# A change to a kernel

A Trainium2 kernel in raw Bass. Each change is traced through the code before it is run; then its result is given, and at the end why.

## The inputs

From the reference program:

~~~python
D_MODEL = 1024
BATCH = 1
SEQ = 512
DEPTH = 1
CTX_LEN = 256
GRID_W = 64
EPS = 1e-6
DN_HEADS = 8
DN_DK = 128
DN_DV = 128
DN_QK = DN_HEADS * DN_DK
DN_V = DN_HEADS * DN_DV
DN_CONV = 3
DN_CHUNK = 64
ATTN_HEADS = 8
ATTN_KV_HEADS = 2
ATTN_GROUP = ATTN_HEADS // ATTN_KV_HEADS
ATTN_DH = 128
ATTN_Q = ATTN_HEADS * ATTN_DH
ATTN_KV = ATTN_KV_HEADS * ATTN_DH
Q_BLOCK = 128
ROPE_THETA = 10000.0
ROPE_FREQS = ATTN_DH // 4
FFN_HIDDEN = 2816
FFN_RES_WEIGHT = 0.5
N_MOD = 9
IN_SIZES = (2 * DN_QK + DN_V, DN_V, 4 * DN_HEADS, ATTN_Q, 2 * ATTN_KV, 2 * D_MODEL)
IN_W = 2 * DN_QK + DN_V + DN_V + 4 * DN_HEADS + ATTN_Q + 2 * ATTN_KV + 2 * D_MODEL
kernel_name = 'hybrid_deltanet_gqa_macaron_prefix_block'
_drawn_inputs = setup_inputs
def setup_inputs(seed: int = 0) -> dict:
    key = jax.random.key(seed)
    ks = jax.random.split(key, 28)
    f32 = jnp.float32
    def nrm(i, shape, std):
        return std * jax.random.normal(ks[i], shape, f32)
    def gain(i, shape):
        return 1.0 + 0.1 * jax.random.normal(ks[i], shape, f32)
    dt = jnp.exp(jax.random.uniform(ks[15], (DEPTH, 2, DN_HEADS), f32, math.log(1e-3), math.log(1e-1)))
    return {
        'x': nrm(0, (BATCH, SEQ, D_MODEL), 1.0),
        'c': nrm(1, (BATCH, D_MODEL), 1.0),
        'ctx': nrm(2, (BATCH, CTX_LEN, D_MODEL), 1.0),
        'c_ctx': nrm(3, (D_MODEL,), 1.0),
        'w_mod': nrm(4, (DEPTH, D_MODEL, N_MOD * D_MODEL), 0.5 * D_MODEL ** -0.5),
        'b_mod': nrm(5, (DEPTH, N_MOD * D_MODEL), 0.01),
        'ffn1_pre': gain(6, (DEPTH, D_MODEL)),
        'ffn1_post': gain(7, (DEPTH, D_MODEL)),
        'ffn1_w_gu': nrm(8, (DEPTH, D_MODEL, 2 * FFN_HIDDEN), D_MODEL ** -0.5),
        'ffn1_w_down': nrm(9, (DEPTH, FFN_HIDDEN, D_MODEL), FFN_HIDDEN ** -0.5),
        'mix_pre': gain(10, (DEPTH, D_MODEL)),
        'mix_post': gain(11, (DEPTH, D_MODEL)),
        'w_in': nrm(12, (DEPTH, D_MODEL, IN_W), D_MODEL ** -0.5),
        'dn_conv': nrm(13, (DEPTH, DN_CONV, 2 * DN_QK + DN_V), DN_CONV ** -0.5),
        'dn_a_log': jnp.log(jax.random.uniform(ks[14], (DEPTH, 2, DN_HEADS), f32, 1.0, 16.0)),
        'dn_dt_bias': dt + jnp.log(-jnp.expm1(-dt)),
        'dn_out_norm': gain(16, (DEPTH, DN_DV)),
        'w_dn_out': nrm(17, (DEPTH, DN_V, D_MODEL), DN_V ** -0.5),
        'attn_q_norm': gain(18, (DEPTH, ATTN_DH)),
        'attn_k_norm': gain(19, (DEPTH, ATTN_DH)),
        'w_attn_out': nrm(20, (DEPTH, ATTN_Q, D_MODEL), ATTN_Q ** -0.5),
        'w_out': nrm(21, (DEPTH, D_MODEL, D_MODEL), D_MODEL ** -0.5),
        'ffn2_pre': gain(22, (DEPTH, D_MODEL)),
        'ffn2_post': gain(23, (DEPTH, D_MODEL)),
        'ffn2_w_gu': nrm(24, (DEPTH, D_MODEL, 2 * FFN_HIDDEN), D_MODEL ** -0.5),
        'ffn2_w_down': nrm(25, (DEPTH, FFN_HIDDEN, D_MODEL), FFN_HIDDEN ** -0.5),
    }
def setup_inputs(seed=0):
    import zlib
    import numpy as np
    out = dict(_drawn_inputs(seed))
    spreads = {}
    factors = {'b_mod': 3.823,
     'ffn1_post': 3.426,
     'attn_q_norm': 8.0,
     'attn_k_norm': 8.0,
     'ffn2_pre': 2.87,
     'ffn2_post': 3.91,
     'dn_out_norm': 3.493}
    for name, (base, spread) in spreads.items():
        noise = np.random.default_rng([zlib.crc32(name.encode()), seed]).standard_normal(out[name].shape)
        drawn = base * np.exp(spread * noise) if base else spread * noise
        out[name] = jnp.asarray(drawn.astype(out[name].dtype))
    for name, factor in factors.items():
        out[name] = (out[name] * factor).astype(out[name].dtype)
    return out
~~~

## The kernel

This version passes the check below. Parts that the changes do not touch are left out, as marked.

~~~python
import numpy as np
import concourse.bass as bass
from concourse import mybir
from concourse.alu_op_type import AluOpType as ALU
from contextlib import ExitStack
ACT = mybir.ActivationFunctionType
AX = mybir.AxisListType
F32 = mybir.dt.float32
F32R = mybir.dt.float32r
BF16 = mybir.dt.bfloat16
I32 = mybir.dt.int32
P = 128
D = 1024
KT = D // P
CTX, SEQ = 256, 512
T = CTX + SEQ
NC_CTX, NC_X = CTX // P, SEQ // P
NCH = NC_CTX + NC_X
EPS = 1e-6
H = 8
# ... lines 21 to 77 left out
def build(nc, W, WMOD, XT, VEC, CONV, CA, CB, OUT, XS, GR):
    ctx = ExitStack()
    with ctx:
# ... lines 81 to 99 left out
        ident, ones, tri_le, tri_ge, swap = (ca[:, i, :] for i in range(5))
# ... lines 101 to 155 left out
        o_dn = at("o_dn", 116, [H, SEQ])
# ... lines 157 to 161 left out
        d_qu = at("d_qu", 148, [2, 4, P])
# ... lines 163 to 166 left out
        d_s = [at(f"d_s{i}", 156 + 3 * i, [NCH, P]) for i in range(2)]
        d_w = at("d_w", 162, [3, 4, P])
        d_vn = at("d_vn", 150, [2, 2, P])
        d_os = at("d_os", 202.25, [SEQ])
# ... lines 171 to 180 left out
        d_o = at("d_o", 204.25, [SEQ])
# ... lines 182 to 211 left out
        ps = ctx.enter_context(nc.psum_tensor("ps", [P, 8, 512], F32))
        S = {}
        def s(name):
            if name not in S:
                S[name] = sem(name)
            return S[name]
        w_loaded = [s(f"w_loaded{i}") for i in range(RING)]
        wmod_loaded = [s(f"wmod_loaded{i}") for i in range(2)]
        psum_read = [s(f"psum_read{i}") for i in range(2)]
        segs_all = [(0, CTX, 0), (CTX, T, 1)]
        segs_x = [(CTX, T, 1)]
        segs_even = [(0, T // 2, 0), (T // 2, T, 1)]
# ... lines 224 to 229 stand in the diff
        def weights(b):
            kept = None
            if isinstance(b.n, int) and B_LAST1 <= b.n < B_QKV:
                kept = (b.n - B_LAST1) % KT - 2
                if 0 <= kept < 4:
                    rows = slice(2 * kept, 2 * kept + 2)
                    return [h[:, rows, CTX:CTX + 3 * P].rearrange("p a (b n) -> p a b n", n=P) for h in (h_hi, h_lo)]
# ... lines 237 to 265 left out
        def xhalf(h):
            return slice(HALF * h, HALF * h + HALF)
# ... lines 268 to 295 left out
        def _(sp):
# ... lines 297 to 313 left out
            def load(n, slot):
                sp.wait_ge(s("w_split"), n - RING + 1)
                sp.dma_start(raw[:, slot], Wv[bass.ds(n, 1)].rearrange("b p k n -> p (b k) n"))\
# ... lines 317 to 322 left out
            for h in range(2):
                for k in range(0, KT, 2):
                    sp.wait_ge(s("x_new"), X_AT["f"] + KT * h + k + 2)
                    sp.dma_start(OUT.rearrange("(k p) t -> p k t", p=P)[:, k:k + 2, xhalf(h)], X2[:, k:k + 2, xhalf(h)])\
# ... lines 327 to 329 left out
        def _(g):
# ... lines 331 to 334 left out
            g.sem_inc(s("head_done"), 1)
# ... lines 336 to 340 left out
            def next_unit(it, u, n):
                g.dma_start(w_mod[:, u], Mv[bass.ds(it * 2 + (n + u), 1)].rearrange("b p k n -> p (b k) n")).then_inc(wmod_loaded[u], 16)
# ... lines 343 to 356 left out
            def rows_load(h):
                g.dma_start(g_row[:].rearrange("p d c n -> p (d c n)"),
                            GR[bass.ds(h, 1)].rearrange("b r n -> b (r n)").to_broadcast([P, 2 * NCH * P])).then_inc(s("d_row"), 16)
# ... lines 360 to 389 left out
            def head(h, final):
# ... lines 391 to 396 left out
                def level(lv, c0=0, c1=NCH):
                    g.tensor_tensor(d_s[lv % 2][:, c0:c1], d_l[:, 0, c0:c1],
                                    off_mask[:, lv, :].unsqueeze(1).to_broadcast([P, c1 - c0, P]),
                                    ALU.mult).then_inc(s("lvl"), 1)
                g.wait_ge(s("t_first"), h * 3 + 3)
                for lv in (1, 2):
                    for gr in range(3):
                        level(lv, 2 * gr, 2 * gr + 2)
# ... lines 405 to 415 left out
                def keys(d):
                    g.wait_ge(s("d_tokc"), h * 2 + 2)
                    g.tensor_tensor(d_kd[:, d], d_ktok[:], bc(hc[:, G_KD + 6 * d:G_KD + 6 * d + 6]),
                                    ALU.mult).then_inc(s("d_kd"), 1)
                for lv in range(3, LEVELS):
                    g.wait_ge(s("sv_q"), h * 18 + 3 * (lv - 2))
                    level(lv)
                    if lv == 3:
                        queries(0)
                    if lv == 4:
                        next_low()
                    if lv == 5:
# ... lines 428 to 451 left out
        def _(a):
            zero, one, eps, eps_q = (small[:, i:i + 1] for i in range(4))
            def split(b):
                src, hi, lo = split_views(b)
                a.wait_ge(w_loaded[b.raw], (b.load + 1) * 16)
                a.activation(hi, src, ACT.Copy).then_inc(s("w_hi"), 1)
# ... lines 458 to 472 left out
            def rstd():
# ... lines 474 to 478 left out
                a.activation(n_rs[:], n_rs[:], ACT.Exp, scale=-0.5).then_inc(s("rstd"), 1)
            def mod_row(i):
# ... lines 481 to 483 left out
                a.activation(m0_row[0:2, i % 2, :], ps[0:2, 6 + i % 2, 0:2 * P], ACT.Copy).then_inc(s("mod_rowc"), 1)
            def norm_tile(k):
# ... lines 486 to 494 left out
                a.activation(h_hi[:, k], n_t2[:, k % 2], ACT.Copy).then_inc(s("h_rounded"), 1)
# ... lines 496 to 519 left out
            def ffn1_rstd(of, h):
# ... lines 521 to 530 left out
                a.activation(rs, rs, ACT.Exp, scale=-0.5).then_inc(s("rstd"), 1)
# ... lines 532 to 537 left out
            def mix_tile(h, k):
# ... lines 539 to 545 left out
                a.activation(h_hi[:, k, part(h)], c_u[:, k % 2], ACT.Copy).then_inc(s("h_rounded"), 1)
# ... lines 547 to 583 left out
            def y_rstd(q, h):
# ... lines 585 to 587 left out
                a.activation(z_ys[:], ps[:, 4 + h, 0:HALF], ACT.Ln, bias=eps, scale=1.0 / D).then_inc(s("ln_ready"), 1)
                a.wait_ge(s("ln_ready"), RS_AT[q, h] + 1)
                a.activation(z_ys[:], z_ys[:], ACT.Exp, scale=-0.5).then_inc(s("rstd"), 1)
            def x_square(h, k):
# ... lines 592 to 595 left out
                a.activation(z_sq[:, k % 2], X2[:, k, xhalf(h)], ACT.Square).then_inc(s("sq_ready"), 1)
            def x_rstd(h):
# ... lines 598 to 600 left out
                a.activation(z_xs[:], ps[:, 6 + h, 0:HALF], ACT.Ln, bias=eps, scale=1.0 / D).then_inc(s("ln_ready"), 1)
                a.wait_ge(s("ln_ready"), RS_AT["x", h] + 1)
                a.activation(z_xs[:], z_xs[:], ACT.Exp, scale=-0.5).then_inc(s("rstd"), 1)
            def h_tile(h, k):
# ... lines 605 to 611 left out
                a.activation(f_hi[:, k, xhalf(h)], z_u[:, k % 4], ACT.Copy).then_inc(s("h_rounded"), 1)
# ... lines 613 to 627 left out
            def ffn(i, b0, seg_list):
                lo = seg_list[0][0]
                for kind, b, n, c, hid in ffn_parts(b0):
# ... lines 631 to 634 left out
                    def up(it):
                        first = i and c == 0 and isinstance(it, int)
                        for j in range(4):
# ... lines 638 to 648 left out
                            else:
                                a.wait_ge(psum_read[blk.pair], blk.turn + 2)
                                p_ = it * 2 + j // 2
                                a.activation(cols(g_hi, g2_hi, i, bass.ds(p_, 1), lo, T), gt[:, lo:T], ACT.Copy).then_inc(s("g_rounded"), 1)
# ... lines 653 to 676 left out
            def item_take(i):
# ... lines 678 to 680 left out
                for l, h_, sg_ in (segs_x if w < T else segs_all if i == 0 else segs_even):
                    o_ = l - (T - w)
                    last = a.activation(i_raw[i % 2][:, o_:o_ + h_ - l], out_bank(blk, (l, h_, sg_)), ACT.Copy)
# ... lines 684 to 686 left out
            def item_rstd(i):
                w = item_width(i)
                a.wait_ge(s("at_ss"), i + 1)
                if w == T:
                    a.activation(i_rs[i % 2][:, 0:CTX], ps[:, 4, 0:CTX], ACT.Ln, bias=eps, scale=1.0 / DH)
                    a.activation(i_rs[i % 2][:, CTX:T], ps[:, 5, 0:SEQ], ACT.Ln, bias=eps, scale=1.0 / DH).then_inc(s("at_ln"), 1)
                else:
                    a.activation(i_rs[i % 2][:, 0:w], ps[:, 4 + i % 2, 0:SEQ], ACT.Ln, bias=eps, scale=1.0 / DH)\
                     .then_inc(s("at_ln"), 1)
                a.wait_ge(s("at_ln"), i + 1)
                a.activation(i_rs[i % 2][:, 0:w], i_rs[i % 2][:, 0:w], ACT.Exp, scale=-0.5).then_inc(s("at_rs"), 1)
            def item_hi(i):
# ... lines 699 to 701 left out
                if i < HKV:
                    a.activation(k_hi[:, i, 0:CTX], a_kc[:, i], ACT.Copy)
                    a.activation(k_hi[:, i, CTX:T], a_t1[:], ACT.Copy).then_inc(s("at_hi"), 1)
                else:
                    a.activation(q_hi[:, i - HKV], a_t1[:], ACT.Copy).then_inc(s("at_hi"), 1)
            def gates_take():
# ... lines 708 to 710 left out
                a.activation(bt[0:16, 0, :], ba[0:16, :], ACT.Exp, scale=-1.0).then_inc(s("ba_e"), 1)
                a.activation(small[32:48, 8:9], vec[32:48, V_ALOG:V_ALOG + 1], ACT.Exp).then_inc(s("ba_e"), 1)
            def gates_softplus():
                a.wait_ge(s("ba_abs"), 2)
                a.activation(bt[32:48, 0, :], bt[32:48, 0, :], ACT.Exp, scale=-1.0).then_inc(s("ba_e"), 1)
                a.wait_ge(s("ba_e"), 3)
                a.activation(bt[32:48, 0, :], bt[32:48, 0, :], ACT.Ln, bias=one[32:48]).then_inc(s("ba_e"), 1)
            def gates_exp():
                a.wait_ge(s("ba_gc"), 1)
                a.activation(bgt[:, 1, :], bgt[:, 0, :], ACT.Exp).then_inc(s("ba_x"), 1)
                a.wait_ge(s("ba_gt"), 1)
                for d in range(2):
                    a.activation(gall[:, :, G_DCY + 6 * d:G_DCY + 6 * d + 6],
                                 ps[:, 6, 384:480].rearrange("p (c e h) -> p e h c", c=NCH, e=2)[:, d], ACT.Exp)\
                     .then_inc(s("ba_x"), 1)
                a.activation(bgt[:, 2, :], bgt[:, 2, :], ACT.Exp).then_inc(s("ba_x"), 1)
# ... lines 727 to 748 left out
            def value_tokens(j):
                a.wait_ge(s("at_vt"), j + 1)
                a.activation(a_v[:, :, j, :].rearrange("p (b c) n -> p b c n", b=2),
                             ps[:, 2 * j:2 * j + 2, 0:384].rearrange("p b (c n) -> p b c n", c=3), ACT.Copy).then_inc(s("at_vc"), 1)
            def evac_pt(i):
                a.wait_ge(s("at_tr"), i + 1)
                t = i % 4
                a.activation(a_pt[i // 4 % 2][:, :, P * t:P * t + P].rearrange("p (b c) n -> p b c n", b=2),
                             ps[:, 0:2, 0:384].rearrange("p b (c n) -> p b c n", c=3), ACT.Copy)\
                 .then_inc(s("at_pt"), 1)
            def out_head(n):
                a.wait_ge(s("at_pv"), n + 1)
                a.activation(o_at[:, n, :], ps[:, 2 + n % 2, 0:SEQ], ACT.Copy).then_inc(s("o_at"), 1)
            for i in range(4 * H):
                t = i % 4
                a.wait_ge(s("at_max"), i + 1)
                a.activation(a_p[:, i % 2, :].rearrange("p (b n) -> p b n", b=2),
                             ps[:, 4 + 2 * (i % 2):6 + 2 * (i % 2), 0:384],
                             ACT.Exp, bias=a_m[:, 1, t:t + 1], scale=DH ** -0.5,
# ... lines 768 to 779 left out
            def take(b):
# ... lines 781 to 783 left out
                a.activation(d_up[:, 1:CTX + 1], ps[:, 2 * b.pair, 0:CTX], ACT.Copy)
                a.activation(d_up[:, CTX + 3:m + 3], ps[:, 2 * b.pair, CTX:m], ACT.Copy)
                a.activation(d_up[:, m + 3:T + 3], ps[:, 2 * b.pair + 1, 0:T - m], ACT.Copy).then_inc(psum_read[b.pair], 1)
            def round_attention(k0, k1):
                for k in range(k0, k1):
                    a.activation(oat_hi[:, k], o_at[:, k], ACT.Copy).then_inc(s("o_rounded"), 1)
            def take_first(b):
                a.wait_ge(s("gemm_done"), b.n + 1)
                a.wait_ge(s("conv"), b.it * 3 + 3)
                a.activation(d_up[:, CTX + 3:T + 3], bank(b, 1), ACT.Copy).then_inc(psum_read[b.pair], 1)
            def split_part(b, k0, k1):
                if k0 == 0:
                    a.wait_ge(w_loaded[b.raw], (b.load + 1) * 16)
                x = a.activation(weights(b)[0][:, k0:k1], raw[:, b.raw, k0:k1], ACT.Copy)
                if k1 == KT:
                    x.then_inc(s("w_hi"), 1)
            def decay(h):
                a.wait_ge(s("d_sgn"), h + 1)
                a.activation(d_t[:], d_t[:], ACT.Exp).then_inc(s("d_e1"), 1)
            def out_round(h):
                a.wait_ge(s("od_add"), h + 1)
                a.activation(od_hi[:], d_os[:], ACT.Copy).then_inc(s("od_hi"), 1)
# ... lines 806 to 817 left out
            def dn_head(h, final):
# ... lines 819 to 821 left out
                for d in range(2):
                    a.activation(d_qd[:, d], g_row[:, d, NC_CTX:], ACT.Exp).then_inc(s("d_qe"), 1)
                a.wait_ge(s("d_tok"), h * 2 + 1)
                for c in range(NCH):
                    x = a.activation(d_qu[:, c // 4, c % 4], ps[:, (2, 7)[c // 3], P * (c % 3):P * (c % 3) + P], ACT.Square,
                                     accum_out=k_sum[:, 0, c:c + 1])
                x.then_inc(s("k_ss"), 1)
                a.activation(d_ktok[:, 0:3].rearrange("p c n -> p (c n)"), ps[:, 2, 0:384], ACT.Copy)
                a.activation(d_ktok[:, 3:6].rearrange("p c n -> p (c n)"), ps[:, 7, 0:384], ACT.Copy).then_inc(s("d_tokc"), 1)
                a.wait_ge(s("k_ss"), h + 1)
                a.activation(k_sum[:, 1], k_sum[:, 0], ACT.Ln, bias=eps).then_inc(s("d_ln"), 1)
                a.wait_ge(s("d_ln"), h * 2 + 1)
                a.activation(k_sum[:, 2], k_sum[:, 1], ACT.Exp, scale=-1.0)
                a.activation(k_sum[:, 3], k_sum[:, 1], ACT.Exp, scale=-0.5).then_inc(s("k_rs"), 1)
# ... lines 836 to 843 left out
                a.activation(d_vtok[:].rearrange("p (b c) n -> p b (c n)", b=2), ps[:, 0:2, 0:384], ACT.Copy).then_inc(s("d_tokc"), 1)
                if not final:
                    a.wait_ge(s("d_eb1"), h + 1)
                    a.activation(hn[:], gall[:, bass.ds(h + 1, 1), :].rearrange("p a n -> p (a n)"), ACT.Copy).then_inc(s("hc"), 1)
# ... lines 848 to 852 left out
                def scaled(c):
                    x = a.activation(d_l[:, 1, c], d_vtok[:, c], ACT.Identity, scale=k_by[:, 0, NCH + c:NCH + c + 1])
                    if c == NCH - 1:
                        x.then_inc(s("d_vb"), 1)
                a.wait_ge(s("d_tokc"), h * 2 + 2)
                a.wait_ge(s("k_by"), h + 1)
# ... lines 859 to 865 stand in the diff
                    if i in (7, 9, 11):
                        split_part(Blk(B_DN, h, 6), (i - 7) // 2 * 3, min((i - 7) // 2 * 3 + 3, KT))
                    if i == 13:
                        a.activation(d_q2[:], d_c[:, 0, CTX + 2:], ACT.Square).then_inc(s("d_q2"), 1)
                for t in range(NCH):
                    for d in range(2):
                        a.wait_ge(s("sc_t"), h * 12 + 2 * t + d + 1)
                        a.activation(d_vn[:, d, t % 2], ps[:, 4 + d, P:2 * P], ACT.Copy, scale=-1.0 if t else 1.0).then_inc(s("sc_n"), 1)
# ... lines 874 to 877 left out
                a.activation(d_os[:], d_o[:], ACT.Square).then_inc(s("od_sq"), 1)
                if final:
                    a.preload_act_table_set(LOG_SET)
                    out_round(h)
                    round_attention(0, 6)
                else:
# ... lines 884 to 893 stand in the diff
            a.wait_ge(s("gemm_done"), first[0].n + 1)
            a.activation(d_up[:, CTX + 3:T + 3], bank(first[0], 1), ACT.Copy).then_inc(psum_read[first[0].pair], 1)
            split(first[0].ahead(2))
            decay(0)
            take(first[1])
            activate(0, first[1].ahead(2), False)
# ... lines 900 to 903 left out
            def merged(it):
                a.wait_ge(s("merged"), it + 1)
                a.activation(m_hi[:, bass.ds(it, 1), :].rearrange("p a n -> p (a n)"), m_b[:], ACT.Copy).then_inc(s("m_rounded"), 1)
# ... lines 907 to 910 left out
            a.wait_ge(s("head_done"), H + 1)
            for k in range(H):
                a.activation(odn_hi[:, k], o_dn[:, k], ACT.Copy).then_inc(s("o_rounded"), 1)
# ... lines 914 to 926 left out
            def out_read(i):
# ... lines 928 to 930 left out
                a.activation(Y2[:, i % KT, xhalf(i // KT)], bank(blk, 1)[:, 0:HALF], ACT.Copy).then_inc(psum_read[blk.pair], 1)
# ... lines 932 to 978 left out
        def _(v):
# ... lines 980 to 986 left out
            def mod_unit(it, u0, j, c0):
                u, slot = u0 + j, j % 2
                v.wait_ge(wmod_loaded[slot], (it * 2 + (u // 2 + 1)) * 16)
                for c in range(c0, 2):
# ... lines 991 to 993 left out
                    v.scalar_tensor_tensor(ps[:, 4 + 2 * way:6 + 2 * way, :].rearrange("p b n -> p (b n)"),
                                               w_mod[:, slot].rearrange("p k n -> p (k n)"), 1.0, sil_row[c][:], ALU.mult, ALU.mult,
                                               accum_out=m_col[:, bass.ds(it * 4 + u, 1), c:c + 1].rearrange("p a b -> p (a b)")).then_inc(s("mod_pass"), 1)
# ... lines 997 to 1078 left out
            def y_scale(q, h, k):
# ... lines 1080 to 1084 left out
                v.tensor_tensor(z_y[:, k % 4], Y2[:, k, xhalf(h)], z_ys[:], ALU.mult).then_inc(s("yn"), 1)
# ... lines 1086 to 1093 left out
            def n_scale(h, k):
# ... lines 1095 to 1100 left out
                v.tensor_tensor(z_t[:, k % 4], X2[:, k, xhalf(h)], z_xs[:], ALU.mult).then_inc(s("nrm_ready"), 1)
            def h_low(h, k):
# ... lines 1103 to 1107 left out
                v.tensor_tensor(f_lo[:, k, xhalf(h)], z_u[:, k % 4], f_hi[:, k, xhalf(h)].bitcast(F32), ALU.subtract).then_inc(s("h_ready"), 1)
# ... lines 1109 to 1124 left out
            def ffn(i, b0, seg_list, mod_from=None):
# ... lines 1126 to 1129 left out
                for kind, b, n, c, hid in ffn_parts(b0):
# ... lines 1131 to 1134 left out
                    def up(it, b=b, c=c, hid=hid, u0=u0):
                        first = i and c == 0 and isinstance(it, int)
                        for j in range(4):
# ... lines 1138 to 1143 left out
                            else:
# ... lines 1145 to 1159 left out
                                v.tensor_tensor(cols(g_lo, g2_lo, i, bass.ds(p_, 1), lo, T), gt[:, lo:T],
                                                cols(g_hi, g2_hi, i, bass.ds(p_, 1), lo, T).bitcast(F32), ALU.subtract).then_inc(s("g_ready"), 1)
# ... lines 1162 to 1209 left out
            def modulation(k):
                if k in MOD0_DVE:
                    i = MOD0_DVE.index(k)
                    v.wait_ge(s("mod0_pass"), 4 * i + 4)
                    shift, scale = m0_col[:, i, 0], m0_col[:, i, 1]
                else:
                    i = MOD0_PE.index(k)
                    v.wait_ge(s("mod_mm"), i + 1)
                    shift, scale = ps[:, 4 + i % 2, 0:2], ps[:, 4 + i % 2, 2:4]
                v.tensor_scalar(mod[:, k, :], shift, vec[:, V_BMOD + k:V_BMOD + k + 1], None, ALU.add)
                v.scalar_tensor_tensor(drv[:, 0, k, :], scale, small[:, 16 + k:17 + k],
# ... lines 1221 to 1387 left out
            def conv_tap(h, j, i):
                lo = CTX + 2 if j == 0 else 0
                n = T + 2 - lo
                c = d_c[:, j, lo:]
                tap = hn[:, 3 * j + i:3 * j + i + 1]
                if i == 0:
                    v.tensor_scalar(c, d_up[:, lo:lo + n], tap, None, ALU.mult).then_inc(s("tap"), 1)
                    return
# ... lines 1396 to 1408 stand in the diff
                step(b[2])
                v.wait_ge(s("d_tri"), h + 1)
                v.tensor_tensor(d_t[:, 0], d_t[:, 0], bc(hc[:, G_BETA:G_BETA + 6]), ALU.mult).then_inc(s("d_eb0"), 1)
                v.wait_ge(s("d_eb0"), h + 1)
                v.wait_ge(s("d_eb1"), h + 1)
                v.sem_inc(s("d_halves"), 1)
# ... lines 1415 to 1429 left out
                def first_factor(gr):
                    v.wait_ge(s("t_set"), h * 3 + gr + 1)
                    v.tensor_tensor(d_kd[:, 0, 2 * gr:2 * gr + 2], d_x[:, 2 * gr:2 * gr + 2],
                                    tri_pair[:, 0, 1].unsqueeze(1).to_broadcast([P, 2, P]), ALU.mult).then_inc(s("t_first"), 1)
                for gr in range(3):
                    if gr == 2:
                        first_factor(0)
                        first_factor(1)
                    v.wait_ge(s("d_l"), h * 3 + gr + 1)
                    x = d_x[:, 2 * gr:2 * gr + 2]
                    v.tensor_tensor(x, d_l[:, 0, 2 * gr:2 * gr + 2], off_mask[:, 0, :].unsqueeze(1).to_broadcast([P, 2, P]),
                                    ALU.mult).then_inc(s("t_off"), 1)
                    v.wait_ge(s("t_off"), h * 3 + gr + 1)
                    v.tensor_tensor(x, x, ident.unsqueeze(1).to_broadcast([P, 2, P]), ALU.add).then_inc(s("t_set"), 1)
                def masked(i):
                    lv, gr = i // 3 + 1, i % 3
                    v.wait_ge(s("sv_t"), h * 21 + (i + 1))
                    v.tensor_tensor(d_w[:, gr].rearrange("p (m c) n -> p m c n", m=2),
                                    ps[:, TRB[gr], 0:2 * P].rearrange("p (c n) -> p c n", c=2).unsqueeze(1).to_broadcast([P, 2, 2, P]),
                                    tri_pair[:, lv - 1].unsqueeze(2).to_broadcast([P, 2, 2, P]), ALU.mult).then_inc(s("sv_w"), 1)
                first_factor(2)
                def first_masked(gr):
                    v.wait_ge(s("sv_t"), h * 21 + gr + 1)
                    v.tensor_tensor(d_w[:, gr, 2:4], ps[:, TRB[gr], 0:2 * P].rearrange("p (c n) -> p c n", c=2),
# ... lines 1454 to 1460 left out
                                        ps[:, 6, 2 * P * x:2 * P * x + 2 * P], ALU.mult)
                    if x == 1:
                        y.then_inc(s("d_am"), 1)
                for gr in range(3):
                    first_masked(gr)
                for i in range(3, 18):
# ... lines 1467 to 1474 stand in the diff
                                    ps[:, TRB[gr], 0:2 * P].rearrange("p (c n) -> p c n", c=2).unsqueeze(1).to_broadcast([P, 2, 2, P]),
                                    tri2.unsqueeze(2).to_broadcast([P, 2, 2, P]), ALU.mult).then_inc(s("sv_r"), 1)
                if not final:
                    v.wait_ge(s("d_qd"), h * 2 + 2)
                def value_low():
                    v.wait_ge(psum_read[Blk(B_DN, h, 4).pair], Blk(B_DN, h, 4).turn + 2)
# ... lines 1481 to 1494 left out
                            v.scalar_tensor_tensor(d_st[:, d], d_st[:, d], hc[:, G_DCY + 6 * d + c:G_DCY + 6 * d + c + 1],
                                                   ps[:, 4 + d, 2 * P:3 * P], ALU.mult, ALU.add).then_inc(s("sc_st"), 1)
                v.wait_ge(s("d_vb"), h * 2 + 2)
                v.wait_ge(s("d_q2"), h + 1)
                for t in range(NCH):
                    if t:
# ... lines 1501 to 1506 stand in the diff
                if not final:
                    v.wait_ge(s("sc_v"), h * 10 + 10)
                    tables(h + 1)
                v.wait_ge(s("sc_o"), h * 8 + 8)
                v.tensor_copy(d_o[:], ps[:, 6, :]).then_inc(s("od_copy"), 1)
                if not final:
# ... lines 1513 to 1516 left out
                v.scalar_tensor_tensor(d_os[:], d_q2[:], EPS * DH * DH, d_os[:], ALU.mult, ALU.add).then_inc(s("od_add"), 1)
# ... lines 1518 to 1520 left out
                v.tensor_tensor(od_lo[:], d_os[:], od_hi[:].bitcast(F32), ALU.subtract).then_inc(s("od_lo"), 1)
                if not final:
                    conv_tap(h + 1, 1, 2)
                    step(nk)
                if final:
                    split_attention(0, 6)
# ... lines 1527 to 1534 stand in the diff
            step(Blk(B_DN, 0, 0))
            conv(0, 0, Blk(B_DN, 0, 0))
            conv(0, 1, Blk(B_DN, 0, 1))
            step(Blk(B_DN, 0, 1))
            dn_head(0, True, False)
# ... lines 1540 to 1547 left out
            def merged(it):
# ... lines 1549 to 1551 left out
                v.tensor_tensor(m_lo[:, bass.ds(it, 1), :].rearrange("p a n -> p (a n)"), m_b[:],
                                m_hi[:, bass.ds(it, 1), :].rearrange("p a n -> p (a n)").bitcast(F32), ALU.subtract)\
# ... lines 1554 to 1556 left out
            for k in range(H):
                v.wait_ge(s("o_rounded"), H + k + 1)
                v.tensor_tensor(odn_lo[:, k], o_dn[:, k], odn_hi[:, k].bitcast(F32), ALU.subtract).then_inc(s("o_split"), 1)
# ... lines 1560 to 1608 left out
        def _(pe):
            def mm(out, lhsT, rhs, start=True, stop=True):
                return pe.matmul(out, lhsT, rhs, start=start, stop=stop)
            def add(out, lhsT, rhs):
                return pe.matmul(out, lhsT, rhs, start=False, stop=True, skip_group_check=True)
            def gemm(b, hi, lo, seg_list, kt=KT, off=0, ready=None):
# ... lines 1615 to 1617 left out
                for k in range(kt):
                    if ready is not None:
                        pe.wait_ge(ready[0], ready[1] + k + 1)
                    for i, (w, x) in enumerate(((wh, hi), (wh, lo), (wl, hi))):
                        for l, h_, sg_ in seg_list:
                            last = mm(out_bank(b, (l, h_, sg_)), w_tile(w, k), x[:, k, l - off:h_ - off],
                                      k == 0 and i == 0, k == kt - 1 and i == 2)
                last.then_inc(s("gemm_done"), 1)
            def pair_slice(b0, k, seg_list, ready):
                for b, kk in ((b0, k), (b0.ahead(1), k - 1)):
# ... lines 1628 to 1634 left out
                    for i, (w, x) in enumerate(((w_hi, h_hi), (w_hi, h_lo), (w_lo, h_hi))):
                        for l, h_, sg_ in seg_list:
                            last = mm(out_bank(b, (l, h_, sg_)), w[:, b.pair, kk, :], x[:, kk, l:h_], kk == 0 and i == 0, kk == KT - 1 and i == 2)
                    if kk == KT - 1:
                        last.then_inc(s("gemm_done"), 1)
            def part_slices(b, h, k0, k1, ready=None):
# ... lines 1641 to 1644 left out
                for k in range(k0, k1):
                    if ready is not None:
                        pe.wait_ge(s("h_ready"), ready + k + 1)
                    for i, (w, x) in enumerate(((w_hi, h_hi), (w_hi, h_lo), (w_lo, h_hi))):
                        last = mm(out_, w[:, b.pair, k, :], x[:, k, part(h)], k == 0 and i == 0, k == KT - 1 and i == 2)
                if h == 2 and k1 == KT:
                    last.then_inc(s("gemm_done"), 1)
            def ffn1_y_sum(h, last):
                out_ = ps[:, 4 + h % 2, 0:CTX]
                if not last:
                    pe.wait_ge(s("ysq_used"), 2 + (KT - 1) * (h + 1))
                    mm(out_, ones, y_acc[:, part(h)], True, False)
                else:
                    pe.wait_ge(s("ysq"), KT * (h + 1))
                    mm(out_, ones, (sg, gt)[(KT - 1) % 2][:, 0:CTX], False, True).then_inc(s("ss_ready"), 1)
            def ffn1_x_sum(h, k):
                pe.wait_ge(s("sq_ready"), KT + KT * h + k + 1)
                mm(ps[:, 6 + h % 2, 0:CTX], ones, c_sq[h // 2][:, k % 4], k == 0, k == KT - 1).then_inc(s("sq_used"), 1)
# ... lines 1663 to 1687 left out
            def silu_rows():
                for c in range(2):
                    for j in range(KT):
                        last = mm(ps[:, 2 * c + j // 4, P * (j % 4):P * (j % 4) + P], silc[:, j, c:c + 1].to_broadcast([P, P]), ident)
                    last.then_inc(s("sil_turned"), 1)
            def sum_squares():
                for j in range(KT // 2):
                    pe.wait_ge(s("sq_pair"), j + 1)
                    for l, h_, sg_ in segs_all:
                        last = mm(ps[:, 4 + sg_, 0:h_ - l], ones, n_sq[:, j % 2, l:h_], j == 0, j == KT // 2 - 1)
                    last.then_inc(s("sq_used"), 2)
            def y_sum(q, h):
                out_ = ps[:, 4 + h, 0:HALF]
                pe.wait_ge(s("ysq_used"), FOLD_AT[q] + 1 + (KT - 1) * (h + 1))
                mm(out_, ones, y_acc[:, half(h)], True, False)
                pe.wait_ge(s("ysq"), SQ_AT[q] + KT * (h + 1))
                mm(out_, ones, sqb[:, (KT * h + KT - 1) % 4], False, True).then_inc(s("ss_ready"), 1)
            def x_sum(h, k):
                pe.wait_ge(s("sq_ready"), 4 * KT + KT * h + k + 1)
                mm(ps[:, 6 + h, 0:HALF], ones, z_sq[:, k % 2], k == 0, k == KT - 1).then_inc(s("sq_used"), 1)
            def first_slice(b, j, h, k):
# ... lines 1709 to 1715 left out
                for i, (w, x) in enumerate(((wh, f_hi), (wh, f_lo), (wl, f_hi))):
                    last = mm(first_bank(b, j)[:, xhalf(h)], w[:, k, :], x[:, k, xhalf(h)], k == 0 and i == 0, k == KT - 1 and i == 2)
# ... lines 1718 to 1744 left out
            def ffn(i, b0, seg_list):
                pairs = i * HID
                for kind, b, n, c, hid in ffn_parts(b0):
# ... lines 1748 to 1750 left out
                    if kind == "up":
                        def body(it, b=b, c=c):
                            first = c == 0 and isinstance(it, int)
                            if first and i:
                                first_up()
                                return
                            for j in range(4):
                                if not first or j >= 2:
# ... lines 1759 to 1774 left out
            def mod_row(i):
# ... lines 1776 to 1779 left out
                for j in range(KT):
                    last = mm(ps[0:2, 6 + i % 2, 0:2 * P], silc[:, j, :], mod0_at(k)[:, :, j, :], j == 0, j == KT - 1)
                last.then_inc(s("mod_row"), 1)
            def mod_columns(i):
# ... lines 1784 to 1786 left out
                for u in range(2):
                    last = mm(ps[:, 4 + i % 2, 2 * u:2 * u + 2], m0_row[0:2, i % 2, P * u:P * u + P], ident[0:2, 0:2])
# ... lines 1789 to 1811 left out
            def item_sum(i):
# ... lines 1813 to 1815 left out
                if i < HKV:
                    mm(ps[:, 4, 0:CTX], ones, i_sq[i % 2][:, 0:CTX])
                    mm(ps[:, 5, :], ones, i_sq[i % 2][:, CTX:T]).then_inc(s("at_ss"), 1)
                else:
                    mm(ps[:, 4 + i % 2, :], ones, i_sq[i % 2][:, 0:SEQ]).then_inc(s("at_ss"), 1)
            def gates_tokens():
                pe.wait_ge(s("ba_bx"), 2)
                for c in range(NCH):
                    last = pe.transpose(ps[:, 6, 48 * c:48 * c + 48], bx[0:48, P * c:P * c + P], ident[0:48, 0:48])
                last.then_inc(s("ba_tr"), 1)
            def gates_sums():
                pe.wait_ge(s("ba_bg"), 1)
                mm(ps[:, 6, 288:336], tri_le, bg[:, :, 32:40])
                mm(ps[:, 6, 336:384], tri_ge, bg[:, :, 40:48])
                mm(ps[:, 6, 384:480], ones, bg[:, :, 32:48]).then_inc(s("ba_sum"), 1)
            def gates_rows():
                pe.wait_ge(s("ba_x"), 3)
                pe.wait_ge(s("ba_gt"), 1)
                pe.transpose(ps[0:96, 6, 0:P], bgt[:, 0, :], ident).then_inc(s("ba_row"), 1)
            def v_tokens(j):
# ... lines 1836 to 1838 left out
                for c in range(NCH):
                    last = pe.transpose(ps[:, 2 * j + c // 3, P * (c % 3):P * (c % 3) + P], v_raw[j][:, P * c:P * c + P], ident)
# ... lines 1841 to 1852 left out
            def scores(i):
# ... lines 1854 to 1856 left out
                for x, (q, kk) in enumerate(((q_hi, k_hi), (q_hi, k_lo), (q_lo, k_hi))):
                    for k in range(2):
                        last = mm(ps[:, 4 + 2 * (i % 2) + k, 0:384], q[:, n, P * t:P * t + P],
                                  kk[:, n // 4, 384 * k:384 * k + 384], x == 0, x == 2)
                last.then_inc(s("at_s"), 1)
            def weigh(i):
# ... lines 1863 to 1866 left out
                for c in range(NCH):
                    last = mm(ps[:, 2 + n % 2, P * t:P * t + P], a_v[:, c, n // 4], a_pt[n % 2][:, c, P * t:P * t + P],
# ... lines 1869 to 1878 left out
            for i in range(4 * H):
# ... lines 1880 to 1888 left out
                for c in range(NCH):
                    last = pe.transpose(ps[:, c // 3, P * (c % 3):P * (c % 3) + P],
                                        a_p[:, i % 2, P * c:P * c + P], ident)
# ... lines 1892 to 1901 left out
            def query(blk, k0, k1):
                for k in range(k0, k1):
                    for i, (w, x) in enumerate(((w_hi, h_hi), (w_hi, h_lo), (w_lo, h_hi))):
                        last = mm(bank(blk, 1), w[:, blk.pair, k, :], x[:, k, CTX:T], k == 0 and i == 0, k == KT - 1 and i == 2)
                return last
            def dn_head(h, final):
                b = [Blk(B_DN, h, j) for j in range(4)]
                off = [c * P + (2 if c >= NC_CTX else 0) for c in range(NCH)]
                def tokens(i):
                    for c in range(NCH):
                        last = pe.transpose(ps[:, ((2, 7), (0, 1))[i][c // 3], P * (c % 3):P * (c % 3) + P],
                                             d_c[:, 1 + i, off[c]:off[c] + P], ident)
                    last.then_inc(s("d_tok"), 1)
                pe.wait_ge(s("d_silu"), h * 3 + 2)
                for c in range(NCH):
                    kc = d_c[:, 1, off[c]:off[c] + P]
                    last = mm(ps[:, 4 + c // 3, P * (c % 3):P * (c % 3) + P], kc, kc)
                last.then_inc(s("d_kk"), 1)
                for c in range(NC_X):
                    last = mm(ps[:, 6, P * c:P * c + P], d_c[:, 1, off[c + NC_CTX]:off[c + NC_CTX] + P],
# ... lines 1922 to 1933 left out
                for gr in range(3):
                    pe.wait_ge(s("t_set"), h * 3 + gr + 1)
                    for k in range(2):
                        last = pe.matmul(ps[:, TRB[gr], P * k:P * k + P], d_x[:, 2 * gr + k], ident, start=k == 0, stop=True,
                                         is_transpose=True, skip_group_check=True)
                    last.then_inc(s("sv_t"), 1)
                query(nx, KT - 2, KT).then_inc(s("gemm_done"), 1)
# ... lines 1941 to 1946 stand in the diff
                    elif gr == 0:
# ... lines 1948 to 1957 stand in the diff
                    pe.wait_ge(s("sv_qc"), h * 18 + (i + 1))
                    if i < 3:
                        pe.wait_ge(s("t_first"), h * 3 + gr + 1)
                    for k in range(2):
                        left = d_kd[:, 0, 2 * gr + k] if i < 3 else d_qu[:, i % 2, 2 + k]
                        last = add(ps[:, TRB[gr], P * k:P * k + P], left, d_qu[:, i % 2, k])
# ... lines 1964 to 1970 left out
                def piece(blk, parts, n):
# ... lines 1972 to 1976 left out
                    for _ in range(n):
                        k, i, (l, h_, sg_) = parts.pop(0)
                        w, x = ((w_hi, h_hi), (w_hi, h_lo), (w_lo, h_hi))[i]
                        last = mm(out_bank(blk, (l, h_, sg_)), w[:, blk.pair, k, :], x[:, k, l:h_], k == 0 and i == 0, k == KT - 1 and i == 2)
# ... lines 1981 to 1984 left out
                def from_keys(t):
                    for d in range(2):
                        c = ORDER[d][t]
                        pe.wait_ge(s("sc_st"), h * 10 + 2 * (t - 1) + d + 1)
                        mm(ps[:, 4 + d, 0:P], d_c[:, 1, off[c]:off[c] + P], d_st[:, d]).then_inc(s("sc_x"), 1)
                def solve(t):
                    for d in range(2):
# ... lines 1992 to 1994 left out
                        mm(ps[:, 4 + d, P:2 * P], d_w[:, c // 2, 2 * d + c % 2], d_rhs[:, d] if t else d_l[:, d, c]).then_inc(s("sc_t"), 1)
                def to_state(t):
                    for d in range(2):
                        pe.wait_ge(s("sc_n"), h * 12 + 2 * t + d + 1)
                        mm(ps[:, 4 + d, 2 * P:3 * P], d_kd[:, d, ORDER[d][t]], d_vn[:, d, t % 2]).then_inc(s("sc_s"), 1)
# ... lines 2000 to 2010 left out
                pe.wait_ge(s("d_tokc"), h * 2 + 2)
# ... lines 2012 to 2045 left out
                mm(ps[:, 7, :], ones_r[:], od_hi[:], True, False)
                mm(ps[:, 7, :], ones_r[:], od_lo[:], False, True).then_inc(s("od_ss"), 1)
# ... lines 2048 to 2109 left out
def _mod_units(w):
    tiles, rows = _tiles(w), _rows(w)
    return np.stack([tiles[u] if u < N_MOD0 and u % KT in MOD0_PE else rows[u] for u in range(N_MOD)])
# ... lines 2113 to 2145 left out
def kernel(**inputs):
# ... lines 2147 to 2153 left out
    rows = nc.dram_tensor("g_rows", [H, 2 * NCH, P], F32, kind="Internal").ap()
    build(nc, *args, out, spill, rows)
    r = run(nc, [arrays], core_ids=[0])
    return np.ascontiguousarray(r.results[0]["out"].T).reshape(1, SEQ, D)
~~~

## The check

Each version is built for the chip and then run in the instruction-level simulator with its race detector on. The run must end, and the outputs must be finite and agree with the reference within bounds. A version can fail by a data race, a semaphore race, a deadlock, NaN or inf, wrong values, a read of memory that it has not written, or a refusal by the build. The simulator fills memory that was never written with NaN and refuses most reads of bytes that still belong to an earlier tile. The race detector takes semaphore waits and drains, with what follows from them, as order. Queue order serves between TensorE's matmuls and transposes, except in the row-tile case below; on another engine it does not order a compute instruction's write after an earlier compute instruction's read, whatever the distance. It also counts as data races, when nothing orders them, two engines on one PSUM bank and 32-partition quadrant, reads included; two matmuls from different row tiles of one tiling mode into one bank and quadrant; and two Pool instructions in which different Q7 cores both read or both write the same 16 partitions, the cores being counted from each operand's start partition. A wait on an engine's compute instruction covers its earlier compute instructions. Most reads of SBUF or PSUM bytes last written under another tensor's name are refused, padding included.

## Change 1, to the kernel above

~~~diff
--- before.py
+++ after.py
@@ -224,6 +224,8 @@
         def bank(blk, seg):
             b = 2 * blk.pair + seg
             return ps[:, b, 0:(CTX, SEQ)[seg]]
+        def solver_out(i):
+            return ps[:, 0 if i == 1 else 2 + i % 2, 0:(2 if i < 3 else 4) * P]
         def out_bank(blk, seg):
             l, h_, sg_ = seg
             return ps[:, 2 * blk.pair + sg_, 0:h_ - l]
@@ -859,7 +861,7 @@
                 for i in range(18):
                     a.wait_ge(s("sv_q"), h * 18 + (i + 1))
                     m = 2 if i < 3 else 4
-                    a.activation(d_qu[:, i % 2, 0:m].rearrange("p c n -> p (c n)"), ps[:, 2 + i % 2, 0:P * m], ACT.Copy)\
+                    a.activation(d_qu[:, i % 2, 0:m].rearrange("p c n -> p (c n)"), solver_out(i), ACT.Copy)\
                      .then_inc(s("sv_qc"), 1)
                     if i < NCH:
                         scaled(i)
@@ -884,10 +886,10 @@
                     activate(h + 1, Blk(B_DN, h, 7))
                 a.wait_ge(s("od_ss"), h + 1)
                 a.activation(d_os[:], ps[:, 7, :], ACT.Ln, bias=eps_q, scale=1.0 / DH).then_inc(s("d_ln"), 1)
+                a.wait_ge(s("d_ln"), h * 2 + 2)
                 if not final:
                     take(Blk(B_DN, h, 6))
-                a.wait_ge(s("d_ln"), h * 2 + 2)
-                a.activation(d_os[:], d_os[:], ACT.Exp, scale=-0.5).then_inc(s("od_rstd"), 1)
+                a.activation(o_dn[:, bass.ds(h, 1), :].rearrange("p a n -> p (a n)"), d_os[:], ACT.Exp, scale=-0.5).then_inc(s("od_rstd"), 1)
             a.wait_ge(s("d_up0"), 1)
             a.activation(ones_r[:], ones, ACT.Copy).then_inc(s("ones_r"), 1)
             first = [Blk(B_DN, 0, j) for j in range(2)]
@@ -1396,13 +1398,11 @@
                 v.wait_ge(s("tap"), h * 6 + (2 * j + i))
                 v.scalar_tensor_tensor(c, d_up[:, lo + i:lo + i + n], tap, c, ALU.mult, ALU.add)\
                  .then_inc(s("tap" if i == 1 else "conv"), 1)
-            def out_rows(h, x):
-                if x == 0:
-                    v.wait_ge(s("od_rstd"), h + 1)
-                    v.wait_ge(s("od_v"), h + 1)
-                y = v.tensor_tensor(o_dn[:, bass.ds(h, 1), xhalf(x)].rearrange("p a n -> p (a n)"), d_o[:, xhalf(x)], d_os[:, xhalf(x)], ALU.mult)
-                if x:
-                    y.then_inc(s("head_done"), 1)
+            def out_rows(h):
+                rows = o_dn[:, bass.ds(h, 1), :].rearrange("p a n -> p (a n)")
+                v.wait_ge(s("od_rstd"), h + 1)
+                v.wait_ge(s("od_v"), h + 1)
+                v.tensor_tensor(rows, d_o[:], rows, ALU.mult).then_inc(s("head_done"), 1)
             def dn_head(h, first, final):
                 b = [Blk(B_DN, h, j) for j in range(4)]
                 conv(h, 2, b[2])
@@ -1467,8 +1467,6 @@
                     masked(i)
                     if 7 <= i < 11:
                         attn_mul((i - 7) // 2, (i - 7) % 2)
-                    if i in (12, 13) and not first:
-                        out_rows(h - 1, i - 12)
                 for gr in range(3):
                     v.wait_ge(s("sv_t"), h * 21 + 18 + gr + 1)
                     v.tensor_tensor(d_w[:, gr].rearrange("p (d c) n -> p d c n", d=2),
@@ -1501,6 +1499,8 @@
                         residual(t)
                     if 0 < t < 4 and not final:
                         conv_tap(h + 1, 0, t - 1)
+                    if t == 4 and not first:
+                        out_rows(h - 1)
                     if t < NCH - 1:
                         new_state(t)
                 value_low()
@@ -1527,8 +1527,7 @@
                 v.scalar_tensor_tensor(d_o[:], d_o[:], vec[:, V_DN:V_DN + 1], d_z[:], ALU.mult, ALU.mult)\
                  .then_inc(s("od_v"), 1)
                 if final:
-                    out_rows(h, 0)
-                    out_rows(h, 1)
+                    out_rows(h)
             v.tensor_copy(hn[:], gall[:, 0]).then_inc(s("hc"), 1)
             v.wait_ge(s("hc"), 1)
             tables(0)
@@ -1941,6 +1940,8 @@
                 def mid(i):
                     lv, gr = i // 3 + 1, i % 3
                     if i == 1:
+                        pe.wait_ge(s("d_tokc"), h * 2 + 2)
+                    if i == 3:
                         pe.wait_ge(psum_read[nx.pair], nx.turn + 2)
                     if lv < 3:
                         pe.wait_ge(s("lvl"), h * 10 + (i + 1))
@@ -1948,10 +1949,10 @@
                         pe.wait_ge(s("lvl"), h * 10 + lv + 4)
                     pe.wait_ge(s("sv_w"), h * 18 + (i + 1))
                     for k in range(2):
-                        last = mm(ps[:, 2 + i % 2, P * k:P * k + P], d_s[lv % 2][:, 2 * gr + k], d_w[:, gr, 2 + k])
+                        last = mm(solver_out(i)[:, P * k:P * k + P], d_s[lv % 2][:, 2 * gr + k], d_w[:, gr, 2 + k])
                     if lv > 1:
                         for k in range(2):
-                            last = pe.transpose(ps[:, 2 + i % 2, P * (2 + k):P * (3 + k)], d_w[:, gr, k], ident)
+                            last = pe.transpose(solver_out(i)[:, P * (2 + k):P * (3 + k)], d_w[:, gr, k], ident)
                     last.then_inc(s("sv_q"), 1)
                 def grow(i):
                     gr = i % 3
~~~

### Trace

1. The diff, hunk by hunk.
 - `solver_out(i)`: bank 0 for i=1, otherwise bank 2 + i%2, with width 256 columns for i<3 and 512 after.
 - ACT solver evacuation reads `solver_out(i)` into `d_qu[:, i % 2, 0:m]`.
 - ACT: the `d_ln` wait moves ahead of `take`; the closing Exp writes row h of `o_dn` instead of `d_os`.
 - DVE `out_rows(h)`: one whole-row, in-place multiply on `o_dn` with one `head_done` increment.
 - DVE: the calls at i=12,13 are removed. A call `out_rows(h - 1)` appears at t=4 of the scan, before `new_state(4)`.
 - DVE final: one call instead of two.
 - PE `mid`: i=1 waits `d_tokc` ≥ 2h+2; the `psum_read[nx.pair]` wait moves to i=3.
 - PE: the mid products and transposes go to `solver_out(i)`.

2. Shapes. For i=0,1,2, lv=1, so no transposes are issued; two [128,128] products fill 256 columns, and ACT has m=2, also 256. For i=3, lv=2: products fill 0:256 and transposes 256:512, with m=4. At i=17, lv=6 and the bank is 3, full width. PE writes and ACT reads call the same function, so the banks agree: 2,0,2,3,2,3,...,3. Each output stays in one bank.

3. Bank 0 at i=1: who holds it? `tokens(1)` puts value transposes in banks 0 and 1, and ACT reads both with `d_vtok ... ps[:, 0:2, 0:384]`, incrementing `d_tokc`. That semaphore gets two increments per head (key copy, value copy), so 2h+2 means the value copy is complete. The new wait covers the write after that read, and the bank conflict.

4. Does anything write bank 0 again before ACT has read mid(1)? `grow(1)` waits `sv_qc` ≥ 18h+2, which is ACT's read of i=1, so PE work after grow(1) is ordered behind it. `piece` is defined after the solver, and PE waits `d_tokc` again at the later printed line. The next query block goes through `query`/`take_first`, which use `bank(blk, 1)`, an odd bank. The values of `TRB` are left out. The transposes into `TRB` come before mid(1) and are read until the end of the solver, so bank 0 could not be one of them without breaking the product; the printed lines do not settle it. The new wait on the value copy fits a bank 0 still holding value tokens when the solver begins.

5. Can the new `d_tokc` wait hang? ACT issues the value copy before its 18-trip loop, even before `a.wait_ge(s("d_tokc"), h * 2 + 2)`. That copy needs `tokens(1)` on PE. The call is left out, but `grow(0)` needs `sv_qc` from ACT's loop, which already lies behind the value copy, so `tokens(1)` must stand before grow(0). Whether it stands before mid(1) as well is in unprinted lines. The natural place is before `query(nx, KT - 2, KT)`, and no printed cycle appears.

6. Bank 3 with the wait moved. The old i=1 wrote bank 3, hence its wait on `psum_read[nx.pair]`, `nx.turn + 2`. In the new code the first solver write into bank 3 is i=3, which carries that wait. i=2 writes bank 2, as before, and its reuse after i=0 is not altered by the change. i=5 writes bank 3 after ACT's read of i=3, and grow(3) waits `sv_qc` for it. The moved wait covers the first use.

7. Matmul flags. mid(1)'s two products use the default start flag; both write disjoint columns of bank 0 and neither accumulates later. The Trainium skill's PSUM page says a `first_mm` clears bits and not data, so the second start does not damage the first product.

8. ACT tail. `d_ln` is incremented at the key Ln (2h+1) and the output Ln (2h+2). The wait for 2h+2 follows the second Ln, so it can be met; moving it before `take` adds only ACT's own completion. The Exp then reads a finished `d_os`, SBUF to SBUF, [128,512] on both sides; ACT may write `o_dn`.

9. Is ACT's `o_dn` row safe from older data? `o_dn` occupies KiB 116 to 132, and row h is 2 KiB. The row is now written at the end of head h rather than in head h+1. The printed per-head buffers are at 148 and above. Rows finished by earlier heads must survive every later head, so head-local buffers cannot live there. Tensors in the left-out lines that share those addresses cannot be checked. The DVE read of the row comes after ACT's write under the same name.

10. Next write under the name `d_os`: ACT's Square in head h+1, after ACT's own Exp read in head h. Same-queue order does not serve for a write after a read on ACT. DVE's `out_rows(h)` waits `od_rstd` ≥ h+1 at t=4 of head h+1, and DVE later issues `od_copy`. Square consumes the copied `d_o` and so needs `od_copy`; its wait is in unprinted lines, but without it the Square would race on `d_o` already. The chain Exp → `od_rstd` → DVE → `od_copy` → Square closes it.

11. `d_o`: `out_rows(h-1)` now reads it late in head h, and `v.tensor_copy(d_o[:], ps[:, 6, :])` overwrites it on the same DVE queue. Is a completion wait between? At t=4, `out_rows` stands before `new_state(4)`, whose increments bring `sc_st` to 10h+10. PE's `from_keys(5)` waits `sc_st` ≥ 10h+2·4+1 and 10h+10, which covers DVE's earlier `out_rows`. The copy waits `sc_o` ≥ 8h+8, PE's last output product of t=5, which follows `from_keys(5)` on PE. The read is finished before the overwrite.

12. Waits inside `out_rows(h-1)`: `od_rstd` ≥ h and `od_v` ≥ h. `od_v` was incremented at the end of DVE's head h-1; `od_rstd` comes from ACT's head h-1, ahead of all ACT work of head h. Neither needs anything DVE does after t=4. With `first` for h=0 the call is skipped; heads 1 to 7 finish rows 0 to 6, and the final call finishes row 7.

13. `head_done` count: Pool's one increment plus eight DVE increments give 9, which is `H + 1` for ACT's closing wait. An intermediate wait inside a head, if any, is in unprinted lines; one placed before t=4 for the increment of this head's `out_rows(h-1)` could hang, but none is printed. The multiply writes over its own input element by element with equal patterns, both tensors in SBUF at partition 0.

14. Forecast. No printed line produces a failure. The riskiest new access is mid(1) in bank 0, closed by the `d_tokc` ≥ 2h+2 wait and released by grow(1)'s `sv_qc` wait. The next is the late `d_o` read, closed by `sc_st` through `sc_o`. The remaining doubt is in unprinted `TRB`, `head_done` and address lines. The version is expected to pass.

Verdict before the run: it passes the check (chance of passing: 80 in 100).

### Result

The version passed the check. It also gave the right result on a Trainium2 chip.

## Why change 1 passed

A near version failed with a data race:

~~~text
PsumBankConflict: PSUM bank conflict (core 0): Activation READ(ps) and the earlier PE WRITE(ps) both use PSUM bank 2, partitions 0-31, and nothing orders them: the earlier instruction is PE instruction #4706 and engine Activation is only synchronized with PE instructions through #4704.
Prior Instruction I-9280 :  PE Matmult out=[dt.float32@ps_set+1408:[[4096, 128], [1, 128]]] in=[dt.float32@d_w_138_set+896:[[1536, 128], [1, 128]], dt.float32@d_s1_137_set+384:[[768, 128], [1, 128]]] start_tensor_calc=True stop_tensor_calc=True tile_size=(128, 128) tile_position=(0, 0)  update:S[sv_q]++1
[cut]
~~~

From that version to this one:

~~~diff
--- before.py
+++ after.py
@@ -226,5 +226,5 @@
             return ps[:, b, 0:(CTX, SEQ)[seg]]
         def solver_out(i):
-            return ps[:, 2, 2 * P * (i % 2):2 * P * (i % 2) + 2 * P] if i < 3 else ps[:, 2 + i % 2, :]
+            return ps[:, 0 if i == 1 else 2 + i % 2, 0:(2 if i < 3 else 4) * P]
         def out_bank(blk, seg):
             l, h_, sg_ = seg
@@ -1940,4 +1940,6 @@
                 def mid(i):
                     lv, gr = i // 3 + 1, i % 3
+                    if i == 1:
+                        pe.wait_ge(s("d_tokc"), h * 2 + 2)
                     if i == 3:
                         pe.wait_ge(psum_read[nx.pair], nx.turn + 2)
~~~

The change could most easily have broken in the solver's second step. Bank 3 is not yet free there, because the `psum_read[nx.pair]` wait has moved to `i == 3`, so `mid(1)` needs another bank while ACT may still be reading `mid(0)` from bank 2. `solver_out` sends it to bank 0: `0 if i == 1 else 2 + i % 2`. Bank 0 had held value tokens, which ACT copies from `ps[:, 0:2, 0:384]` before incrementing `d_tokc`; `pe.wait_ge(s("d_tokc"), h * 2 + 2)` places PE's write after that copy.

The near version kept i=0, 1 and 2 all in bank 2, splitting columns by `2 * P * (i % 2)`. Its run stopped on an ACT read of `ps` against PE instruction #4706, a product into bank 2 that increments `sv_q`, with ACT synchronized only through #4704. The output offset 1408 with the operand offsets points to the second product of `mid(1)`, and the ACT read is likely the copy of `mid(0)`. Disjoint columns do not help. The rule, stated by the message and by the Trainium skill's PSUM page, is that two engines may not use one bank and 32-partition quadrant unordered. In the passing version i=2 returns to bank 2; the loop that places `mid(2)` is left out, but `grow(0)` before it is enough, since its wait `sv_qc` ≥ 18h+1 covers ACT's read of i=0.

The trace in hindsight. The forecast was right. Step 3, with the bank list in step 2, decided it: bank 0 and its `d_tokc` wait. Step 11's recount also holds: `sc_st` reaches 10h+10 after t=4, and `from_keys(5)` waits for it.

Steps 4, 5, 9, 10 and 13 rested partly on left-out lines: the values of `TRB`, the place of `tokens(1)`, addresses sharing `o_dn`'s space, Square's wait, and intermediate `head_done` waits. The pass settles these for the checker, and the chip gave the right result too. Step 6 passed over bank 2 at i=2 with "as before", without naming the `sv_qc` wait that orders it; that was the neighbourhood of the near version's failure.

To carry over. When a solver's output rotation between PSUM banks is changed, list the bank of each trip and find, for each write, the wait that covers the other engine's last read of that whole bank, since disjoint columns of one bank still conflict.
